# A change to a kernel

A Trainium2 kernel in raw Bass. Each change is traced through the code before it is run; then its result is given, and at the end why.

## The inputs

From the reference program:

~~~python
D_MODEL = 2048
BATCH = 1
SEQ = 256
DEPTH = 1
CHUNK = 64
N_MIXERS = 4
CONV_KERNEL = 31
LN_EPS = 1e-5
RWKV_HEAD_DIM = 64
RWKV_HEADS = D_MODEL // RWKV_HEAD_DIM
DECAY_LORA = 96
AAA_LORA = 96
GATE_LORA = 256
GN_EPS = 64e-5
SHORT_KERNEL = 3
FOX_HEAD_DIM = 128
FOX_HEADS = D_MODEL // FOX_HEAD_DIM
Q_BLOCK = 128
D_FF = 4 * D_MODEL
RMS_EPS = 1e-6
D_MIX = D_MODEL
D_POOL = D_MIX // 2
POOL_WINDOWS = (2, 4, 8, 16)
N_POOL_GROUPS = len(POOL_WINDOWS)
POOL_GROUP = D_POOL // N_POOL_GROUPS
D_ATTN = D_MIX - D_POOL
N_HEADS = 8
HEAD_DIM = D_ATTN // N_HEADS
IDX_HEADS = 16
IDX_DIM = 64
INDEXER_SCALE = (IDX_HEADS * IDX_DIM) ** -0.5
MAX_TOPK = 256
N_BUCKETS = 32
MAX_DISTANCE = 128
PEER_HEADS = 8
PEER_KEYS = 128
N_EXPERTS = PEER_KEYS * PEER_KEYS
PEER_QDIM = 256
PEER_HALF = PEER_QDIM // 2
PEER_TOPK = 16
PEER_CHUNK = 128
ALPHA = (2 * DEPTH) ** 0.25
BETA = (8 * DEPTH) ** -0.25
NEG_INF = -1e30
D_IN = sum(SPLIT_SIZES)
_drawn_inputs = setup_inputs
def setup_inputs(seed=0):
    out = dict(first_inputs(seed))
    for name, value in second_inputs(seed + 1).items():
        if name != "x":
            out[name + "_2"] = value
    return out
def setup_inputs(seed=0):
    import zlib
    import numpy as np
    out = dict(_drawn_inputs(seed))
    spreads = {}
    factors = {'norm1_g': 3.041,
     'cc_b_in': 3.117,
     'cc_ln_g': 2.944,
     'cc_ln_b': 3.298,
     'ln2_b_2': 2.79,
     'norm2_g': 3.358,
     'cc_dw_b': 3.354,
     'cc_b_out': 3.996}
    for name, (base, spread) in spreads.items():
        noise = np.random.default_rng([zlib.crc32(name.encode()), seed]).standard_normal(out[name].shape)
        drawn = base * np.exp(spread * noise) if base else spread * noise
        out[name] = __import__('jax').numpy.asarray(drawn.astype(out[name].dtype))
    for name, factor in factors.items():
        out[name] = (out[name] * factor).astype(out[name].dtype)
    return out
~~~

## The kernel

This version passes the check below. Parts that the changes do not touch are left out, as marked.

~~~python
from contextlib import ExitStack
import concourse.bass as bass
from concourse import mybir
F32 = mybir.dt.float32
F32R = mybir.dt.float32r
U32 = mybir.dt.uint32
ACT = mybir.ActivationFunctionType
ALU = mybir.AluOpType
AX = mybir.AxisListType.X
P = 128
TOK = 256
NT = TOK // P
D = 2048
# ... lines 14 to 34 left out
KEYS = 128
SLOTS = PEER_HEADS * PEER_TOPK
RING = 8
DENSE = 1344
CUTS = (0, 512, 1024, DENSE)
PIECES = len(CUTS) - 1
EARLY = CUTS[2]
REST = D - DENSE
# ... lines 43 to 46 left out
PARTS = 4
PART = TOK // 2 // PARTS
HALF = SLOTS // 2
SHARE = HALF // PARTS
# ... lines 51 to 67 left out
def build(nc, a, out):
    with ExitStack() as ctx:
        def sem(name):
            return ctx.enter_context(nc.semaphore(name))
        def at(name, offset, shape, dtype=F32):
            return nc.alloc_sbuf_tensor_at(name, [shape[0], *shape[1:]], dtype, offset=offset)
        KB = 1024
# ... lines 75 to 77 left out
        o_z = base + 128 * KB
# ... lines 79 to 137 left out
        L = (at("L0", o_z + 32 * KB, [P, HEADS, P]), at("L1", o_z + 48 * KB, [P, HEADS, TOK]))
        pT = (at("pT0", o_z + 36 * KB, [P, HEADS, P]), at("pT1", o_t, [P, 2 * HEADS, P]))
        poolw = at("poolw", o_t, [P, 4, 2, 256])
        pbuf = at("pbuf", o_t + 8 * KB, [P, 2, 2, 16 + TOK])
        vnat = at("vnat", o_t + 8 * KB, [P, NT, HEADS * P])
        qh = at("qh", o_z, [P, KT // 2, TOK])
        wq_spare = (at("wq_t", o_t, [P, 8, 512]), at("wq_z1", o_z + 8 * KB, [P, 4, 512]), at("wq_z2", o_z + 24 * KB, [P, 4, 512]))
        def query_weight(g, k):
            if g % 2 == 0:
                return raw[:, k // 4, k % 4, :]
            return wq_spare[0][:, k, :] if k < 8 else wq_spare[k // 4 - 1][:, k % 4, :]
        hnat = at("hnat", o_z + 16 * KB, [P, NT, D])
        s_sc = (at("s_sc0", o_z + 32 * KB, [P, KT, KEYS]), at("s_sc1", o_z + 40 * KB, [P, KT, KEYS]))
        o = o_z + 48 * KB
        s_wk = at("s_wk", o, [P, 4, KEYS]); o += 2 * KB
        cand = at("cand", o, [P, 2, 256]); o += 2 * KB
        cwork = at("cwork", o, [P, 2, 256]); o += 2 * KB
        onehot = at("onehot", o, [P, 2, 32, PEER_TOPK]); o += 4 * KB
        subk = at("subk", o, [P, 2, P]); o += KB
        subT = at("subT", o, [P, 2, KEYS]); o += KB
        val16 = at("val16", o, [P, 4, 16]); o += 256
        pos16 = at("pos16", o, [P, 4, 16], U32); o += 256
        posf = at("posf", o, [P, 4, 16]); o += 256
        best = at("best", o, [P, 32]); o += 128
        bpos = at("bpos", o, [P, 32], U32); o += 128
        bij = at("bij", o, [P, 2, 32], U32); o += 256
        bijf = at("bijf", o, [P, 2, 32]); o += 256
        assert o <= o_z + 64 * KB
        o = o_c + C_CAUSAL * 4
        eid = at("eid", o, [P, NT, SLOTS], U32); o += KB
        o_gate = o
        gate = at("gate", o, [P, NT, SLOTS]); o += KB
# ... lines 170 to 175 stand in the diff
        o += 32
        bn = at("bn", o, [P, NT, 5, 6]); o += 256
        fstat = at("fstat", o, [P, NT, 8]); o += 64
        assert o <= o_c + C_ALPHA * 4
# ... lines 180 to 185 stand in the diff
        stack = at("stack", o, [P, PART]); o += 128
        eid_half = at("eid_half", o, [P, HALF]); o += 256
        eidf = eid_half[:, 0:32]
        part_eid = at("part_eid", o, [P, HALF], U32); o += 256
        part_gate = at("part_gate", o_z + 16 * KB - 1536, [P, PARTS, PARTS, SHARE])
        part_coef = at("part_coef", o_z + 16 * KB - 512, [P, SLOTS])
        hpart = (at("hpart0", o_z + 32 * KB, [P, D]), at("hpart1", o_z + 48 * KB, [P, D]))
        assert o <= o_c + C_END * 4 + V_END * 4 + 5 * KB
        rows_split = at("rows_split", o_hi, [P, RING // 2, D])
        rows_act = at("rows_act", o_ah, [P, RING // 2, D])
        rows_raw = at("rows_raw", o_raw, [P, RING // 2, D])
        def row(t, j):
            if j < RING // 2:
                return rows_split[:, j, :]
            return (rows_raw if t else rows_act)[:, j - RING // 2, :]
        part_row = {**{f"s{j}": rows_split[:, j, :] for j in range(4)}, **{f"r{j}": rows_raw[:, j, :] for j in range(4)},
                    "x1": at("row_x1", o_z + 40 * KB, [P, D])[:], "x2": at("row_x2", o_z + 56 * KB, [P, D])[:],
                    "x3": at("row_x3", o_z + 16 * KB, [P, D])[:], "x4": at("row_x4", o_z + 24 * KB, [P, D])[:]}
        def last_use(name):
            return TOK // 2 + HALF + max(n for n, used in enumerate(PART_ROWS) if used == name)
        wmat = at("wmat", base, [P, NT * PARTS, KEYS, PART])
        hot = at("hot", o_z, [P, 2, 2, 4, KEYS])
# ... lines 208 to 217 stand in the diff
        vrow = [vrows_z[:, j, :] for j in range(V_ROWS)] + [at("vrow6", o_gate, [P, REST])[:],
                                                            at("vrow7", o_c + C_END * 4, [P, REST])[:]]
        v_raw = at("v_raw", o_v, [P, V_SLOTS, DENSE])
        v_lo = at("v_lo", o_v, [P, V_SLOTS, DENSE], F32R)
        gb = (at("gain", base, [P, D]), at("shift2", base + 16 * KB, [P, D]))
        y = at("y", base + 48 * KB, [P, NT, D])
        def psum(name):
            return ctx.enter_context(nc.psum_tensor(name, [P, 512], F32))
        bank = [psum(f"bank{m}") for m in range(4)]
        misc = [psum(f"misc{m}") for m in range(2)]
        late_pair = ctx.enter_context(nc.psum_tensor("late_pair", [P, 1024], F32))
        misc += [late_pair[:, 0:512], late_pair[:, 512:1024]]
        rest_sum = late_pair[:, 0:REST]
        x_banks = misc + bank[1:4] + bank[0:1]
        scratch = nc.dram_tensor("bias_rows", [HEADS * P * 384], F32).ap()
        def sems(*names):
            return [sem(n) for n in names]
        raw_in = sems(*[f"raw_in{c}" for c in range(4)])
        hi_done, lo_done = sems("hi_done", "lo_done")
        sub_used = sem("sub_used")
        bank_done = sems(*[f"bank_done{m}" for m in range(4)])
        bank_free = sems(*[f"bank_free{m}" for m in range(4)])
        passed = sem("passed")
        consts_in, cst2_in, rows_in = sems("consts_in", "cst2_in", "rows_in")
        part_in = sems(*[f"part_in{c}" for c in range(4)])
        xsq_ok, xsc_ok = sems("xsq_ok", "xsc_ok")
        xadd_ok, ssq_ok, sum_ok, proj_ok = sems("xadd_ok", "ssq_ok", "sum_ok", "proj_ok")
        vt_ps, vt_ok, x_ps, x_ok = sems("vt_ps", "vt_ok", "x_ps", "x_ok")
        rbB_ok, brow_ps, brow_ok, brow_out = sems("rbB_ok", "brow_ps", "brow_ok", "brow_out")
        conv_step, dve_step, diag_ok, taps_ps = sems("conv_step", "dve_step", "diag_ok", "taps_ps")
        rsq_ok, hidh_ok, hid_ok = sems("rsq_ok", "hidh_ok", "hid_ok")
        NORMS = ("rms1", "lnc", "rms2", "rms3", "ln1")
# ... lines 250 to 266 left out
        keyT_ps, keyT_ok, coefT_ps, coefT_ok, oh_ok, quad_ps, mat_ok = sems(
            "keyT_ps", "keyT_ok", "coefT_ps", "coefT_ok", "oh_ok", "quad_ps", "mat_ok")
# ... lines 269 to 274 left out
        vhi_ok, vlo_ok, ghi_ok, glo_ok, piece_used, vring_ok = sems(
            "vhi_ok", "vlo_ok", "ghi_ok", "glo_ok", "piece_used", "vring_ok")
# ... lines 277 to 311 left out
        def _(sp):
            def conv_chunk(c, g):
                for half in range(2):
                    sp.dma_start(raw[:, c, :, 256 * half:256 * half + 256],
                                 w_conv[bass.ds(g, 1), :, 4 * c:4 * c + 4, half, :]
                                 .rearrange("o p k n -> (o p) k n")).then_inc(raw_in[c], 16)
            def chunk(c, view, g, G):
                sp.wait_ge(lo_done, G * SUBS + (2 * c + 2 - SUBS))
                sp.dma_start(raw[:, c, :, :], view[bass.ds(g, 1), :, 4 * c:4 * c + 4, :]
                             .rearrange("o p k n -> (o p) k n")).then_inc(raw_in[c], 16)
            sp.dma_start(cst[:, 0:C_CAUSAL], a["table"][:, 0:C_CAUSAL]).then_inc(BT_in, 16)
            for half in range(2):
                cols = slice(half * D // 2, (half + 1) * D // 2)
                for t in range(NT):
                    sp.dma_start(xnat[:, t, cols], a["x"][0, t * P:(t + 1) * P, cols]).then_inc(part_in[2 * half + t], 16)
            for c in range(2):
                conv_chunk(c, 0)
            for name, col in VEC:
                v = a[name].rearrange("(r c) -> r c", c=P) if name == "final_g" else a[name][0].rearrange("(r c) -> r c", c=P)
                sp.dma_start(vecs[col % P:col % P + v.shape[0], col // P, :], v).then_inc(consts_in, 16)
            sp.dma_start(dwn[0:4 * TAPS, :], a["cc_dw"][0].rearrange("j (c n) -> (j c) n", c=4)).then_inc(rows_in, 16)
            for c in range(2, 4):
                conv_chunk(c, 0)
            sp.dma_start(cst[:, C_CAUSAL:C_END], a["table"][:, C_CAUSAL:C_END]).then_inc(cst2_in, 16)
            with sp.Fori(1, G_OUT) as g:
                for c in range(4):
                    sp.wait_ge(lo_done, g * SUBS + (2 * c + 2 - SUBS))
                    conv_chunk(c, g)
            with sp.Fori(0, 4) as g:
                for c in range(4):
                    chunk(c, w_co, g, g + G_OUT)
            with sp.Fori(0, 4) as q:
                for part, view in enumerate((w_1, w_2)):
                    with sp.Fori(0, 4) as g:
                        for c in range(4):
                            chunk(c, view[bass.ds(q, 1)].rearrange("o g p k n -> (o g) p k n"), g,
                                  q * 8 + g + (G_MLP + 4 * part))
            for i, g in enumerate(PROJ_ORDER):
                for c in range(4):
                    chunk(c, w_pr, g, G_PROJ + i)
            with sp.Fori(0, 4) as g:
                for c in range(4):
                    chunk(c, w_mx, g, g + G_MIX)
            for c in range(4):
                chunk(c, w_qr, 0, G_QRY)
            sp.wait_ge(n_var["ln1"], 1)
            sp.dma_start(wq_spare[0][:], w_qr[1, :, 0:8, :]).then_inc(wq_t_in, 16)
            for i in range(1, 3):
                sp.dma_start(wq_spare[i][:], w_qr[1, :, 4 + 4 * i:8 + 4 * i, :]).then_inc(wq_z_in, 16)
            for c in range(4):
                if c < 3:
                    sp.wait_ge(sub_used, G_QRY * 7 + (2 * c + 2))
                else:
                    sp.wait_ge(bank_done[1], G_QRY + 1)
                sp.dma_start(raw[:, c, :, :], w_qr[2, :, 4 * c:4 * c + 4, :]).then_inc(raw_in[c], 16)
            sp.wait_ge(bank_done[3], G_QRY + 2)
            sp.dma_start(wq_spare[0][:], w_qr[3, :, 0:8, :]).then_inc(wq_t_in, 16)
            for i in range(1, 3):
                sp.dma_start(wq_spare[i][:], w_qr[3, :, 4 + 4 * i:8 + 4 * i, :]).then_inc(wq_z_in, 16)
            def value_rows(i, slot):
# ... lines 372 to 378 stand in the diff
            value_rows(0, 0)
            sp.wait_ge(row_used, RING + NT * SLOTS)
            for i in range(1, V_SLOTS):
                value_rows(i, i)
            for i in range(V_SLOTS, KEYS):
                if i == KEYS - 8:
                    load_gains()
                sp.wait_ge(piece_used, PIECES * (i - V_SLOTS + 3))
                value_rows(i, i % V_SLOTS)
            for t in range(NT):
                for half in range(2):
                    cols = slice(half * D // 2, (half + 1) * D // 2)
                    sp.wait_ge(y_ok, 2 * t + half + 1)
                    sp.dma_start(out[0, t * P:(t + 1) * P, cols], y[:, t, cols]).then_inc(y_out, 16)
            sp.wait_ge(y_out, 2 * 16 * NT)
        @block.gpsimd
        def _(pool):
            def low_group(G, first, end):
                for s in range(first, end):
                    pool.wait_ge(hi_done, G * SUBS + (s + 1))
                    nc.gpsimd.tensor_tensor(w_lo[:, s % 4], raw[:, s // 2, 2 * (s % 2):2 * (s % 2) + 2, :],
                                            w_hi[:, s % 4].bitcast(F32), ALU.subtract).then_inc(lo_done, 1)
            def low_weights(first, end):
                with pool.Fori(first, end) as G:
                    low_group(G, 0, SUBS)
            def first_tap_added(G):
                pool.wait_ge(z_ok, 2 * G + 2)
                pool.wait_ge(conv_step, CONV_STEPS * G + CONV_STEPS)
                pool.sem_inc(passed, 1)
                z = Z[:, bass.ds(2 * G, 2), :]
                nc.gpsimd.tensor_tensor(z, z, first_tap[:], ALU.add).then_inc(zsum_ok, 1)
                pool.wait_ge(zsum_ok, 2 * G + 1)
                pool.sem_inc(passed, 1)
# ... lines 412 to 497 left out
        def _(pe):
# ... lines 499 to 868 left out
            pe.sem_inc(piece_used, 2 * PIECES)
# ... lines 870 to 875 left out
            def turn_weights():
                pe.wait_ge(coef_ok, 1)
                pe.wait_ge(pe_dot_ok, PE_DOT_OK + PE_LATE)
                nc.tensor.transpose(misc[2][:, 0:P], coef[:, 0, :], ident).then_inc(coefT_ps, 1)
            def alpha_tokens(t):
                for c in range(PIECES):
# ... lines 882 to 889 left out
            def to_parts(src, at_col, n):
                pe.wait_ge(half_ok, n)
                for q in range(PARTS):
# ... lines 893 to 895 left out
            def part_weights(q):
# ... lines 897 to 899 left out
                nc.tensor.matmul(misc[2][:, 0:PART], part_coef[:], stack[:], start=False, stop=True).then_inc(coefT_ps, 1)
# ... lines 901 to 939 left out
            pe.wait_ge(turned_ok, TURNED_OK + 4 * len(PE_ROWS))
            turn_keys(0)
            pe.wait_ge(row_used, RING + (SLOTS // RING - 1) * RING)
            part_tokens(0)
            pe.wait_ge(key_neg_ok, 1)
            alpha_tokens(0)
            turn_weights()
            quads(0, 8)
            to_parts(eid_half[:], 0, 1)
            quads(8, 8)
            to_parts(gate[:, 1, HALF:SLOTS], 256, 2)
            pe.wait_ge(hn_ok, 13)
            turn_keys(1)
            pe.wait_ge(keyT_ok, 1)
            part_tokens(1)
            for q in range(2):
                part_weights(q)
                part_tokens(2 + q)
                if q:
                    pe.wait_ge(half_ok, 3)
                    pe.wait_ge(hn_ok, 9 + 4 * PARTS)
                    alpha_tokens(1)
                quads(16 + 4 * q, 4)
            part_weights(2)
            pe.wait_ge(coefT_ok, PARTS)
            quads(24, 1)
            part_weights(3)
            pe.wait_ge(coefT_ok, 1 + PARTS)
            quads(25, 7)
            pe.wait_ge(mat_ok, 2 + 2 * SLOTS // 4)
            nc.tensor.transpose(misc[3][:, 0:P], coefT[:, 1, :], ident).then_inc(coefT_ps, 1)
            def products(i, c, t, stop=False):
# ... lines 972 to 983 stand in the diff
                        for t in range(NT):
                            last = products(i, c, t)
                        last.then_inc(piece_used, 1)
                    continue
                for t in range(NT):
                    for c in range(PIECES):
                        products(i, c, t, stop=True).then_inc(mixed_ok, 1)
        @block.scalar
        def _(act):
            def round_sub(G, s, raw_count):
                act.wait_ge(raw_in[s // 2], raw_count)
                if s >= 4:
                    act.wait_ge(sub_used, G * 7 + (s - 3))
                elif s == 3:
                    if not (isinstance(G, int) and G == 0):
                        act.wait_ge(bank_done[3], G)
                elif not (isinstance(G, int) and G == 0):
                    act.wait_ge(sub_used, G * 7 + (s - 2))
                nc.scalar.copy(w_hi[:, s % 4], raw[:, s // 2, 2 * (s % 2):2 * (s % 2) + 2, :]).then_inc(hi_done, 1)
            def ahead(G, now, then, last=False, middle=None, first=3):
                for s in range(first, SUBS):
                    round_sub(G, s, now)
                if middle:
                    middle()
                if not last:
                    for s in range(3):
                        round_sub(G + 1, s, then)
            def landed(G):
                return (G + 9) * 16
            def squares(n, src, first, end):
                nc.scalar.activation(T[:, first:end, :], src[:, first:end, :], ACT.Square).then_inc(n_sq[n], 1)
            def first_mean(n, ps, out):
                act.wait_ge(n_mean[n], 1)
                nc.scalar.mul(out, ps, TO_MEAN).then_inc(n_meansb[n], 1)
            def rest_of_mean(n, ps, pair):
                act.wait_ge(n_mean[n], 2)
                nc.scalar.mul(pair[:, 0, :], ps, -1.0).then_inc(n_meansb[n], 1)
                nc.scalar.activation(pair[:, 1, :], ps, ACT.Square).then_inc(n_meansb[n], 1)
# ... lines 1022 to 1024 left out
            def rms_tiles(n, g, base):
                for m in range(4):
                    k = 4 * g + m
                    act.wait_ge(n_out[n], k + 1)
                    nc.scalar.copy(A_hi[:, k, :], T[:, k, :]).then_inc(n_hi[n], 1)
# ... lines 1030 to 1038 left out
            for half in range(2):
# ... lines 1040 to 1043 left out
                if half == 0:
                    act.wait_ge(vt_ps, 1)
                    nc.scalar.copy(VT[:, 0:KT], bank[0][:, 0:KT]).then_inc(vt_ok, 1)
            act.wait_ge(warm_xeps_ok, 2)
            nc.scalar.activation(xstat[:, :, 6], xstat[:, :, 5], ACT.Sqrt).then_inc(xsq_ok, 1)
            for r in range(8):
                act.wait_ge(x_ps, r + 1)
                nc.scalar.copy(X[:, 2 * r:2 * r + 2, :], x_banks[r][:].rearrange("p (k t) -> p k t", k=2)).then_inc(x_ok, 1)
            for s in range(2):
                round_sub(0, s, 32)
            for r in range(8):
# ... lines 1055 to 1057 left out
                nc.scalar.copy(A_hi[:, 2 * r:2 * r + 2, :], T[:, 2 * r:2 * r + 2, :]).then_inc(n_hi["rms1"], 1)
# ... lines 1059 to 1077 left out
            def taps_in():
                act.wait_ge(vt_ps, 3)
                nc.scalar.copy(dwT[:, :, 0:TAPS].rearrange("p (c b) j -> p b c j", c=4),
                               misc[3][:, 0:16 * TAPS].rearrange("p (b j c) -> p b c j", b=4, c=4)).then_inc(vt_ok, 1)
            def bias_rows_out(first, end):
                for h in range(first, end):
                    act.wait_ge(brow_ps, h + 1)
                    nc.scalar.copy(brow[:, h, :], misc[h % 3][:, 0:384]).then_inc(brow_ok, 1)
# ... lines 1086 to 1088 left out
            nc.scalar.copy(VT[:, KT:V_END], misc[3][:, KT:V_END]).then_inc(vt_ok, 1)
# ... lines 1090 to 1139 left out
            for c, (first, end) in enumerate(CHUNKS):
# ... lines 1141 to 1145 left out
                nc.scalar.copy(B_hi[:, first:end, :], T[:, first:end, :]).then_inc(n_hi["lnc"], 1)
# ... lines 1147 to 1157 left out
            def fold_banks(G):
                for m in range(4):
                    act.wait_ge(bank_done[m], G + 1)
                    act.sem_inc(passed, 1)
                    nc.scalar.copy(fold[:, m, :], bank[m][:, TOK:2 * TOK]).then_inc(fold_ok, 1)
# ... lines 1163 to 1206 left out
            def keys_twice():
                nc.scalar.copy(twice[:], ident[0:IDX_DIM, 0:IDX_DIM].unsqueeze(1).broadcast_to([IDX_DIM, 2, IDX_DIM])
                               ).then_inc(wt2_ok, 1)
            def tail():
                act.wait_ge(tail_ps, 1)
                nc.scalar.copy(kw[:], misc[0][0:IDX_DIM + IDX_HEADS, 0:TOK]).then_inc(tail_ok, 1)
# ... lines 1213 to 1215 left out
                nc.scalar.copy(kidx[:], misc[2][:, 0:TOK]).then_inc(tail_ok, 1)
# ... lines 1217 to 1231 left out
            def values(i):
                for kb in range(NT):
                    act.wait_ge(v_ps, 2 * i + kb + 1)
                    nc.scalar.copy(vnat[:, kb, 512 * i:512 * i + 512], misc[2 + kb][:]).then_inc(v_ok, 1)
            def turned(b, before):
                for r in range(2 * (b + 1)):
                    act.wait_ge(pT_ps, before + r + 1)
                    nc.scalar.copy(pT[b][:, 4 * r:4 * r + 4, :], misc[r][:].rearrange("p (i q) -> p i q", i=4)
# ... lines 1240 to 1253 left out
            for p in range(2):
                act.wait_ge(pm_ok, 4 * p + 4)
                nc.scalar.copy(A_hi[:, 4 * p:4 * p + 4, :], proj[:, 4 * p:4 * p + 4, :]).then_inc(pm_hi, 1)
            values(1)
            for n, (b, i) in enumerate(((1, 0), (0, 0), (1, 1), (0, 1))):
                act.wait_ge(att_ps, n + 1)
                nc.scalar.copy(A_hi[:, 8 + 4 * i:12 + 4 * i, b * P:(b + 1) * P],
# ... lines 1261 to 1277 left out
            def query_out(g, m):
                act.wait_ge(bank_done[m], G_QRY + g + 1)
                nc.scalar.copy(qh[:, 4 * (g % 2) + m, :], bank[m][:, 0:TOK]).then_inc(bank_free[m], 1)
            def scores(src, t, first, n):
                nc.scalar.copy(s_sc[t][:, first:first + n, :], src[:, 0:n * P].rearrange("p (i k) -> p i k", i=n)
# ... lines 1283 to 1287 left out
            def head_0_out(t, m):
# ... lines 1289 to 1292 left out
                nc.scalar.copy(qh[:, m, t * P:(t + 1) * P], bank[2 * t + m][:, 0:P]
                               ).then_inc(bank_free[2 + m] if t else fq_ok, 1)
            def head_1_out(m):
                act.wait_ge(bank_done[m], G_QRY + 1)
                nc.scalar.copy(qh[:, 2 + m, :], bank[m][:, 0:TOK]).then_inc(bank_free[m], 1)
# ... lines 1298 to 1301 left out
            def tokens_out(first):
                for r in range(first, first + 4):
                    act.wait_ge(hn_ps, r + 1)
                    nc.scalar.copy(hnat[:, r // 4, 512 * (r % 4):512 * (r % 4) + 512], misc[r % 4][:]).then_inc(hn_ok, 1)
# ... lines 1306 to 1311 left out
            nc.scalar.copy(subT[:], misc[3][:, 0:2 * P].rearrange("p (i k) -> p i k", i=2)).then_inc(subT_ok, 1)
# ... lines 1313 to 1329 left out
            def hot_quad(t, r, h):
# ... lines 1331 to 1333 left out
                for k in range(2):
                    for i in range(4):
                        nc.scalar.activation(hot[:, h, k, i, :], cst[:, C_IOTA:C_IOTA + KEYS], ACT.Abs,
# ... lines 1337 to 1346 left out
            def weights_out(t, q, r, h):
                act.wait_ge(quad_ps, 2 * r + (h + 8 * q + 32 * t + 3))
                act.sem_inc(passed, 1)
                nc.scalar.copy(wmat[:, t * PARTS + q, :, bass.ds(8 * r + 4 * h, 4)].rearrange("p i n -> p n i"),
                               misc[2 + h][:].rearrange("p (n i) -> p n i", n=4)).then_inc(mat_ok, 1)
            def part_quads(t, q, more):
                with act.Fori(0, 4 if more else 3) as r:
                    for h in range(2):
                        weights_out(t, q, r, h)
                        hot_quad(t, r + (4 * q + 1), h)
                if not more:
                    for h in range(2):
                        weights_out(t, q, 3, h)
            def weigh(t, first, end):
                act.wait_ge(row_used, RING + SLOTS * t + end)
                nc.scalar.activation(gelu[:, t, first:end], dots[:, t, first:end], ACT.Gelu).then_inc(gelu_ok, 1)
            def part_gelu(q):
                weigh(1, HALF + q * SHARE, HALF + (q + 1) * SHARE)
            def part_coefT(q):
                act.wait_ge(coefT_ps, 2 + q)
                nc.scalar.copy(coefT[:, 1, q * PART:(q + 1) * PART], misc[2][:, 0:PART]).then_inc(coefT_ok, 1)
            def part_tokens_out(q):
                for c in range(4):
                    act.wait_ge(hn_ps, 8 + 4 * q + c + 1)
                    nc.scalar.copy(hpart[q % 2][:, 512 * c:512 * c + 512], (bank[2], misc[1])[c % 2][:]).then_inc(hn_ok, 1)
            def keys_out(t):
                act.wait_ge(keyT_ps, t + 1)
                nc.scalar.mul(neg_key[:], misc[t][:, 0:2 * P].rearrange("p (s n) -> p s n", s=2), -1.0).then_inc(key_neg_ok, 1)
                if t:
                    nc.scalar.copy(keyT[:], misc[t][:, 0:2 * P].rearrange("p (s n) -> p s n", s=2)).then_inc(keyT_ok, 1)
                act.wait_ge(key_neg_ok, t + 1)
            def soft(t):
                act.wait_ge(gcen_ok, t + 1)
                nc.scalar.activation(gate[:, t, :], gate[:, t, :], ACT.Exp).then_inc(gexp_ok, 1)
            def value_high(i, cols):
                if cols.start == 0:
# ... lines 1383 to 1391 stand in the diff
                for c in range(4):
                    act.wait_ge(turned_ps, TURNED_PS + 4 * n + c + 1)
                    nc.scalar.copy(rowT[:, n % 2, 512 * c:512 * c + 512], turn_banks[c][:]).then_inc(turned_ok, 1)
            for n, (r, j) in enumerate(PE_ROWS):
                if (r, j) == (SOFT_AT, 3):
                    act.wait_ge(eid_ok, CHOSEN.index((0, 3)) + 1)
                    nc.scalar.copy(pick[:].rearrange("p q (b n) -> p q b n", b=PARTS),
                                   ident.rearrange("p (q n) -> p q n", q=PARTS)
                                   .unsqueeze(2).broadcast_to([P, PARTS, PARTS, PART])).then_inc(hn_ok, 1)
                    soft(0)
                    load_table(ACT.Gelu, 6)
                row_turned_out(n)
            keys_out(0)
            part_tokens_out(0)
            act.wait_ge(pe_dot_ok, PE_DOT_OK + PE_LATE)
            weigh(0, 0, SLOTS)
            act.wait_ge(coefT_ps, 1)
            nc.scalar.copy(coefT[:, 0, :], misc[2][:, 0:P]).then_inc(coefT_ok, 1)
            act.sem_inc(mat_ok, 2)
            act.wait_ge(coefT_ok, 1)
            for h in range(2):
                hot_quad(0, 0, h)
            for q in range(3):
                part_quads(0, q, True)
            soft(1)
            load_table(ACT.Gelu, 4)
            part_quads(0, 3, False)
            keys_out(1)
            weigh(1, 0, HALF)
            act.wait_ge(eid_ok, len(CHOSEN))
            part_tokens_out(1)
            for q in range(2):
                part_gelu(q)
                part_coefT(q)
                part_tokens_out(2 + q)
                act.wait_ge(coefT_ok, 2 + q)
                for h in range(2):
                    hot_quad(1, 4 * q, h)
                part_quads(1, q, False)
            part_gelu(2)
            early, late = slice(0, EARLY), slice(EARLY, DENSE)
            act.wait_ge(row_used, RING + last_use("x2") + 1)
            value_high(0, early)
            value_high(0, late)
            part_coefT(2)
            part_gelu(3)
            for h in range(2):
                weights_out(1, 2, 0, h)
            part_coefT(3)
            for q in range(2, 4):
                with act.Fori(1 if q == 2 else 0, 4) as r:
                    for h in range(2):
# ... lines 1444 to 1456 stand in the diff
                act.wait_ge(var_ok, t + 1)
                nc.scalar.activation(fstat[:, t, 3:4], fstat[:, t, 2:3], ACT.Sqrt).then_inc(rt_ok, 1)
        @block.vector
        def _(dve):
            step = Steps(dve, dve_step)
            V = nc.vector
            def over_tiles(tile, n):
                return tile.unsqueeze(1).broadcast_to([P, n, tile.shape[1]])
            def normalise(n, src, sums, pair, scaled, low):
                def less_rest(c):
                    first, end = CHUNKS[c]
                    tiles = src[:, first:end, :]
                    step(V.tensor_tensor(tiles, tiles, over_tiles(pair[:, 0, :], end - first), ALU.add))
                dve.wait_ge(n_meansb[n], 3)
                less_rest(0)
                dve.wait_ge(n_var[n], 1)
                V.scalar_tensor_tensor(rstd[:], sums[:, 0:TOK], LN_EPS, pair[:, 1, :], ALU.add, ALU.subtract
                                       ).then_inc(n_eps[n], 1)
                less_rest(1)
                dve.wait_ge(n_root[n], 1)
                step(V.reciprocal(rstd[:], root[:]))
                scaled(0)
                scaled(1)
                for c in range(2, len(CHUNKS)):
                    less_rest(c)
                    low(c - 2)
                    scaled(c)
                for c in range(len(CHUNKS) - 2, len(CHUNKS)):
                    low(c)
            def reciprocal_root(n, ps, eps, done):
                dve.wait_ge(done, 1)
                V.tensor_scalar(rstd[:], ps[:, 0:TOK], eps, None, ALU.add).then_inc(n_eps[n], 1)
                dve.wait_ge(n_root[n], 1)
                step(V.reciprocal(rstd[:], root[:]))
            def low_part(n, c, src, hi, lo):
                first, end = CHUNKS[c]
                dve.wait_ge(n_hi[n], c + 1)
                V.tensor_tensor(lo[:, first:end, :], src[:, first:end, :], hi[:, first:end, :].bitcast(F32), ALU.subtract
                                ).then_inc(n_op[n], (end - first) // 2)
            def rms_tiles(n, g, gain, base):
# ... lines 1497 to 1500 left out
                for m in range(4):
                    k = 4 * g + m
                    dve.wait_ge(n_hi[n], k + 1)
                    V.tensor_tensor(A_lo[:, k, :], T[:, k, :], A_hi[:, k, :].bitcast(F32), ALU.subtract
# ... lines 1505 to 1533 left out
            def low_pair(r):
                dve.wait_ge(n_hi["rms1"], r + 1)
                V.tensor_tensor(A_lo[:, 2 * r:2 * r + 2, :], T[:, 2 * r:2 * r + 2, :],
                                A_hi[:, 2 * r:2 * r + 2, :].bitcast(F32), ALU.subtract).then_inc(n_op["rms1"], 1)
# ... lines 1538 to 1613 left out
            def folded(q, G, g, late):
                for m in range(4):
                    dve.wait_ge(fold_ok, q * 32 + (16 * late + 4 * g + m + 1))
                    V.tensor_tensor(sq[:, m, :], bank[m][:, 0:TOK], fold[:, m, :], ALU.add).then_inc(bank_free[m], 1)
            def mlp_in(q):
                for g in range(4):
# ... lines 1620 to 1624 left out
                    for m in range(4):
                        dve.wait_ge(rsq_ok, q * 16 + (4 * g + m + 5))
                        dve.wait_ge(hidh_ok, q * 16 + (4 * g + m + 1))
                        V.tensor_tensor(B_lo[:, 4 * g + m, :], sq[:, m, :], B_hi[:, 4 * g + m, :].bitcast(F32),
                                        ALU.subtract).then_inc(hid_ok, 1)
# ... lines 1630 to 1713 left out
            def pooled(g, src):
                v = proj[:, 2 * g:2 * g + 2, :]
                V.tensor_tensor(v, pbuf[:, src, :, 16:16 + TOK], v, ALU.subtract).then_inc(pooled_ok, 1)
# ... lines 1717 to 1726 left out
            def softmax_in(b, fills):
# ... lines 1728 to 1736 left out
                V.tensor_tensor(l, l, stat[:, 0, :].unsqueeze(2).broadcast_to([P, HEADS, nk]), ALU.subtract
# ... lines 1738 to 1752 left out
            for p in range(2):
                dve.wait_ge(pm_hi, p + 1)
                V.tensor_tensor(A_lo[:, 4 * p:4 * p + 4, :], proj[:, 4 * p:4 * p + 4, :],
                                A_hi[:, 4 * p:4 * p + 4, :].bitcast(F32), ALU.subtract).then_inc(mix_op, 2)
            for n, (b, i) in enumerate(((1, 0), (0, 0), (1, 1), (0, 1))):
                dve.wait_ge(att_hi, n + 1)
                hs = slice(8 + 4 * i, 12 + 4 * i)
                V.tensor_tensor(A_lo[:, hs, b * P:(b + 1) * P], misc[n][:].rearrange("p (i q) -> p i q", i=4),
                                A_hi[:, hs, b * P:(b + 1) * P].bitcast(F32), ALU.subtract).then_inc(att_lo, 1)
# ... lines 1762 to 1833 left out
            def experts_of(t, g, *head):
# ... lines 1835 to 1848 left out
                step(V.scalar_tensor_tensor(eidf[:, 0:16 * n], eijs[:, t, 0, mine], float(KEYS), eijs[:, t, 1, mine],
# ... lines 1850 to 1852 left out
                step(V.tensor_tensor(gate[:, t, mine].rearrange("p (h k) -> p h k", k=16), b3,
                                     b3[:, :, 0:1].broadcast_to([P, n, 16]), ALU.subtract))
# ... lines 1855 to 1894 left out
            iota = cst[:, C_IOTA:C_IOTA + KEYS]
# ... lines 1896 to 1903 left out
            def membership():
                step(V.tensor_reduce(member[:], ident.rearrange("p (b n) -> p b n", b=PARTS), AX, ALU.add), hold=False)
                step(V.tensor_reduce(stack[:], ident.rearrange("p (b n) -> p n b", b=PARTS), AX, ALU.add), hold=False)
# ... lines 1907 to 1909 left out
            def experts_to_parts():
                step(V.scalar_tensor_tensor(eid_half[:], eijs[:, 1, 0, HALF:SLOTS], float(KEYS), eijs[:, 1, 1, HALF:SLOTS],
                                            ALU.mult, ALU.add))
                dve.sem_inc(half_ok, 1)
            def of_members(col):
                return V.tensor_tensor(part_gate[:], bank[3][:, col:col + 256].rearrange("p (q b s) -> p q b s", q=PARTS, b=PARTS),
                                       member[:].unsqueeze(1).unsqueeze(3).broadcast_to([P, PARTS, PARTS, SHARE]), ALU.mult)
            def experts_in_parts():
                dve.wait_ge(half_ps, 1)
                step(of_members(0))
                step(V.tensor_reduce(eid_half[:].rearrange("p (q s) -> p q s", q=PARTS),
                                     part_gate[:].rearrange("p q b s -> p q s b"), AX, ALU.add))
                V.tensor_copy(part_eid[:], eid_half[:]).then_inc(eid_ok, 1)
            def gates_in_parts():
                dve.wait_ge(half_ps, 2)
                step(of_members(256))
                dve.sem_inc(half_ok, 1)
            def one_hots(r):
                for h in range(2):
                    q = 2 * r + (h + 32)
                    dve.wait_ge(quad_ps, q + 1)
                    V.tensor_tensor(hot[:, h, 1], iota.unsqueeze(1).broadcast_to([P, 4, KEYS]),
                                    keyT[:, 1, bass.ds(8 * r + 4 * h, 4)].unsqueeze(2)
                                    .broadcast_to([P, 4, KEYS]), ALU.is_equal).then_inc(oh_ok, 1)
                    for i in range(4):
                        V.tensor_scalar(hot[:, h, 0, i, :], iota,
                                        keyT[:, 0, bass.ds(8 * r + (4 * h + i), 1)],
                                        coefT[:, 1, bass.ds(8 * r + (4 * h + i), 1)],
                                        ALU.is_equal, ALU.mult).then_inc(oh_ok, 1)
            def coefficients(t, n):
                dve.wait_ge(gelu_ok, t + 1)
                V.tensor_tensor(coef[:, t, 0:n], gelu[:, t, 0:n], gate[:, t, 0:n], ALU.mult).then_inc(coef_ok, 1)
            def part_coefficients(q):
                dve.wait_ge(gelu_ok, 3 + q)
                dve.wait_ge(coefT_ps, 1 + q)
                mine = slice(HALF + q * SHARE, HALF + (q + 1) * SHARE)
                V.tensor_tensor(part_coef[:, HALF:SLOTS].rearrange("p (b s) -> p b s", b=PARTS), part_gate[:, q],
                                gelu[:, 1, mine].unsqueeze(1).broadcast_to([P, PARTS, SHARE]), ALU.mult).then_inc(coef_ok, 1)
            def value_low(i):
# ... lines 1949 to 1959 stand in the diff
                dve.wait_ge(row_used, N * RING + (RING + j))
                before = rest[:, t, :] if n % SLOTS == 0 else rest_sum
                after = rest[:, t, :] if n % SLOTS == SLOTS - 1 else rest_sum
                V.scalar_tensor_tensor(after, vrow[j], coef[:, t, n % SLOTS:n % SLOTS + 1],
                                       before, ALU.mult, ALU.add).then_inc(row_used, 1)
            choose(0, 0, 0)
            dve.wait_ge(hn_ok, 4)
            expert_dots(0, 0, 1)
            choose(0, 0, 1)
            expert_dots(0, 1, 1)
            choose(0, 1)
            expert_dots(0, 2, 2)
            choose_within(0, 2, 0, 4)
            choose_within(1, 0, 0, 5, 0)
            expert_dots(0, 6, 1)
            choose_within(1, 0, 0, 7, 1)
            choose_within(0, 3, 0, 8)
            dve.sem_inc(gcen_ok, 1)
            expert_dots(0, 9, 1)
            choose_within(1, 1, 0, 10)
            expert_dots(0, 11, 1)
            choose_within(1, 2, 0, 12)
            gates(0)
            expert_dots(0, 13, 3)
            dve.wait_ge(hn_ok, 8)
            expert_dots(1, 0, 1, 0, 1)
            coefficients(0, SLOTS)
            expert_dots(1, 0, 1, 1)
            expert_dots(1, 1, 1)
            choose_within(1, 3, 1, 2)
            expert_dots(1, 3, 1)
            dve.sem_inc(gcen_ok, 1)
            experts_to_parts()
            membership()
            expert_dots(1, 4, 1)
            experts_in_parts()
            expert_dots(1, 5, 3)
            gates(1)
            dve.sem_inc(half_ok, 1)
            part_dots(0, 0, SHARE)
            coefficients(1, HALF)
            part_dots(1, 0, 2)
            gates_in_parts()
            part_coefficients(0)
            part_dots(1, 2, SHARE - 2)
            part_dots(2, 0, 7)
            part_coefficients(1)
            part_dots(2, 7, SHARE - 7)
            part_dots(3, 0, SHARE - 2)
            part_coefficients(2)
            value_low(0)
            part_dots(3, SHARE - 2, 2)
            dve.wait_ge(keyT_ok, 1)
            dve.wait_ge(coefT_ok, PARTS)
            with dve.Fori(EARLY_STEPS // 2 - 16, EARLY_STEPS // 2 - 15) as r:
                one_hots(r)
            part_coefficients(3)
            with dve.Fori(EARLY_STEPS // 2 - 15, EARLY_STEPS // 2 - 12) as r:
                one_hots(r)
            dve.wait_ge(coefT_ok, 1 + PARTS)
            with dve.Fori(EARLY_STEPS // 2 - 12, 16) as r:
                one_hots(r)
            dve.wait_ge(rest_ok, 1)
            dve.wait_ge(coef_ok, 2 + PARTS)
            dve.wait_ge(coefT_ps, 2 + PARTS)
# ... lines 2025 to 2031 stand in the diff
                gathered(2 * i + 1)
            def norm_stats(t):
                f = fstat[:, t, :]
                for c in range(2):
                    cols = slice(c * REST % 512, REST if c else REST % 512)
                    step(V.bn_stats(bn[:, t, PIECES + c, :], rest[:, t, cols]), hold=False)
                for c in range(PIECES):
                    dve.wait_ge(mixed_ok, PIECES * t + c + 1)
                    step(V.bn_stats(bn[:, t, c, :], acc[t][c][:, 0:CUTS[c + 1] - CUTS[c]]), hold=c == PIECES - 1)
                step(V.bn_aggr(f[:, 0:2], bn[:, t]))
                V.tensor_scalar(f[:, 2:3], f[:, 1:2], LN_EPS, None, ALU.add).then_inc(var_ok, 1)
            acc = ((bank[0], bank[1], misc[0]), (bank[2], bank[3], misc[1]))
            def norm_out(t, half):
                f = fstat[:, t, :]
                if half == 0:
                    dve.wait_ge(rt_ok, t + 1)
                    step(V.reciprocal(f[:, 4:5], f[:, 3:4]))
                for c in range(2 * half, 2 * half + 2):
                    cols = slice(CUTS[c], CUTS[c + 1]) if c < PIECES else slice(DENSE, D)
                    src = acc[t][c][:, 0:cols.stop - cols.start] if c < PIECES else rest[:, t, :]
                    step(V.scalar_tensor_tensor(y[:, t, cols], src, f[:, 0:1], gb[0][:, cols], ALU.subtract, ALU.mult),
                         hold=c % 2)
                cols = slice(half * D // 2, (half + 1) * D // 2)
                V.scalar_tensor_tensor(y[:, t, cols], y[:, t, cols], f[:, 4:5], gb[1][:, cols],
                                       ALU.mult, ALU.add).then_inc(y_ok, 1)
            dve.wait_ge(row_used, (NT + 2) * (SLOTS // RING) * RING + RING)
            norm_stats(0)
            norm_stats(1)
            dve.wait_ge(gb_in, GAIN_IN + 32)
            for t in range(NT):
                for half in range(2):
                    norm_out(t, half)
def shape_table():
# ... lines 2065 to 2078 left out
    t[:, C_IOTA:C_IOTA + KEYS] = np.arange(KEYS)
# ... lines 2080 to 2106 left out
~~~

## The check

Each version is built for the chip and then run in the instruction-level simulator with its race detector on. The run must end, and the outputs must be finite and agree with the reference within bounds. A version can fail by a data race, a semaphore race, a deadlock, NaN or inf, wrong values, a read of memory that it has not written, or a refusal by the build. The simulator fills memory that was never written with NaN and refuses most reads of bytes that still belong to an earlier tile. The race detector takes semaphore waits and drains, with what follows from them, as order. Queue order serves between TensorE's matmuls and transposes, except in the row-tile case below; on another engine it does not order a compute instruction's write after an earlier compute instruction's read, whatever the distance. It also counts as data races, when nothing orders them, two engines on one PSUM bank and 32-partition quadrant, reads included; two matmuls from different row tiles of one tiling mode into one bank and quadrant; and two Pool instructions in which different Q7 cores both read or both write the same 16 partitions, the cores being counted from each operand's start partition. A wait on an engine's compute instruction covers its earlier compute instructions. Most reads of SBUF or PSUM bytes last written under another tensor's name are refused, padding included.

## Change 1, to the kernel above

~~~diff
--- before.py
+++ after.py
@@ -170,6 +170,7 @@
         dots = at("dots", o, [P, NT, SLOTS]); o += KB
         gelu = at("gelu", o, [P, NT, SLOTS]); o += KB
         coef = at("coef", o, [P, NT, SLOTS]); o += KB
+        o_eijs = o
         eijs = at("eijs", o, [P, NT, 2, SLOTS]); o += 2 * KB
         gsum = at("gsum", o, [P, NT, PEER_HEADS]); o += 64
         ering = at("ering", o, [P, 2, RING], U32); o += 64
@@ -180,6 +181,7 @@
         o = o_c + C_END * 4
         pick = at("pick", o, [P, PARTS, P]); o += 2 * KB
         keyT = at("keyT", o, [P, 2, P]); o += KB
+        o_coefT = o
         coefT = at("coefT", o, [P, NT, P]); o += KB
         neg_key = at("neg_key", o, [P, 2, P]); o += KB
         member = at("member", o, [P, PARTS]); o += 64
@@ -208,10 +210,10 @@
         v_bytes = DENSE * 4
         o_v = o_z + 64 * KB - (V_SLOTS + 1) * v_bytes
         v_hi = (at("v_hi0", o_v + V_SLOTS * v_bytes, [P, DENSE], F32R), at("v_hi1", o_z, [P, DENSE], F32R))
-        g_lo = at("g_lo", o_z + v_bytes, [P, 2, NT, P], F32R)
+        g_lo = (at("g_lo0", o_z + v_bytes, [P, 2, NT, P], F32R), at("g_lo1", o_eijs, [P, 2, NT, P], F32R))
         assert v_bytes + 2 * KB <= 8 * KB
         rest = at("rest", o_z + 8 * KB, [P, NT, REST])
-        g_hi = at("g_hi", o_z + 8 * KB + NT * REST * 4, [P, 2, NT, P], F32R)
+        g_hi = (at("g_hi0", o_z + 8 * KB + NT * REST * 4, [P, 2, NT, P], F32R), at("g_hi1", o_coefT, [P, 2, NT, P], F32R))
         assert 8 * KB + NT * REST * 4 <= 16 * KB - 1536 and 8 * KB + NT * REST * 4 + 2 * KB <= 16 * KB
         vrows_z = at("vrows", o_z + 16 * KB, [P, V_ROWS, REST])
         assert o_z + 16 * KB + V_ROWS * REST * 4 <= o_v and REST * 4 <= 3 * KB
@@ -372,7 +374,7 @@
                 sp.dma_start(v_raw[:, slot], w_v[i]
                              ).then_inc(v_in[slot], 16)
             def load_gains():
-                sp.wait_ge(glo_ok, KEYS // 2)
+                sp.wait_ge(glo_ok, KEYS // 4)
                 for i, name in enumerate(("ln2_g", "ln2_b")):
                     sp.dma_start(gb[i][:], a[name].broadcast_to([P, D])).then_inc(gb_in, 16)
             sp.wait_ge(row_used, RING + TOK // 2 + HALF + 3 * SHARE)
@@ -972,12 +974,12 @@
                 cols = slice(CUTS[c], CUTS[c + 1])
                 vh, vl = v_hi[i % 2][:, cols], v_lo[:, i % V_SLOTS, cols]
                 dst = acc[t][c][:, 0:CUTS[c + 1] - CUTS[c]]
-                gh, gl = g_hi[:, i % 2, t, :], g_lo[:, i % 2, t, :]
+                gh, gl = g_hi[i // 2 % 2][:, i % 2, t, :], g_lo[i // 2 % 2][:, i % 2, t, :]
                 nc.tensor.matmul(dst, gh, vh, start=False, stop=False)
                 nc.tensor.matmul(dst, gh, vl, start=False, stop=False)
                 return nc.tensor.matmul(dst, gl, vh, start=False, stop=stop)
             for i in range(KEYS):
-                pe.wait_ge(glo_ok, i + 1)
+                pe.wait_ge(glo_ok, i // 2 + 1)
                 pe.wait_ge(vlo_ok, i + 1)
                 if i < KEYS - 1:
                     for c in range(PIECES):
@@ -1383,9 +1385,10 @@
                     act.wait_ge(v_in[i % V_SLOTS], 16 * (i // V_SLOTS) + 32)
                     act.wait_ge(piece_used, PIECES * i + 2)
                 nc.scalar.copy(v_hi[i % 2][:, cols], v_raw[:, i % V_SLOTS, cols]).then_inc(vhi_ok, 1)
-            def weights_high(i):
-                act.wait_ge(piece_used, PIECES * i + 3)
-                nc.scalar.copy(g_hi[:, i % 2].rearrange("p t (q n) -> p (t q) n", q=PARTS), wmat[:, :, i, :]).then_inc(ghi_ok, 1)
+            def weights_high(pair):
+                act.wait_ge(piece_used, 2 * PIECES * max(pair, 1))
+                nc.scalar.copy(g_hi[pair % 2][:].rearrange("p k t (q n) -> p (t q) k n", q=PARTS),
+                               wmat[:, :, 2 * pair:2 * pair + 2, :]).then_inc(ghi_ok, 1)
             def row_turned_out(n):
                 if n >= 2:
                     act.wait_ge(pe_dot_ps, PE_DOT_PS + n - 1)
@@ -1444,13 +1447,11 @@
                         weights_out(1, q, r, h)
             act.wait_ge(mat_ok, 2 + 2 * SLOTS // 4)
             weights_high(0)
-            for i in range(1, 4):
+            act.wait_ge(coefT_ps, 2 + PARTS)
+            for i in range(1, KEYS):
                 value_high(i, early)
-                weights_high(i)
-                value_high(i, late)
-            for i in range(4, KEYS):
-                value_high(i, early)
-                weights_high(i)
+                if i % 2 and i < KEYS - 1:
+                    weights_high((i + 1) // 2)
                 value_high(i, late)
             load_table(ACT.Sqrt, 5)
             for t in range(NT):
@@ -1949,11 +1950,10 @@
                 dve.wait_ge(vhi_ok, 2 * i + 2)
                 V.tensor_tensor(v_lo[:, i % V_SLOTS], v_raw[:, i % V_SLOTS], v_hi[i % 2][:].bitcast(F32),
                                 ALU.subtract).then_inc(vlo_ok, 1)
-            def weights_low(i):
-                dve.wait_ge(ghi_ok, i + 1)
-                V.tensor_tensor(g_lo[:, i % 2].rearrange("p t (q n) -> p (t q) n", q=PARTS), wmat[:, :, i, :],
-                                g_hi[:, i % 2].bitcast(F32).rearrange("p t (q n) -> p (t q) n", q=PARTS),
-                                ALU.subtract).then_inc(glo_ok, 1)
+            def weights_low(pair):
+                dve.wait_ge(ghi_ok, pair + 1)
+                low, high = (g[pair % 2][:].rearrange("p k t (q n) -> p (t q) k n", q=PARTS) for g in (g_lo, g_hi))
+                V.tensor_tensor(low, wmat[:, :, 2 * pair:2 * pair + 2, :], high.bitcast(F32), ALU.subtract).then_inc(glo_ok, 1)
             def gathered(n):
                 j, N, t = n % RING, NT * rounds + n // RING, n // SLOTS
                 dve.wait_ge(row_in[j], 16 * N + 16)
@@ -2025,7 +2025,8 @@
             V.tensor_copy(coef[:, 1, :], misc[3][:, 0:P]).then_inc(coefT_ok, 1)
             dve.wait_ge(coefT_ok, 2 + PARTS)
             for i in range(KEYS):
-                weights_low(i)
+                if i % 2 == 0:
+                    weights_low(i // 2)
                 gathered(2 * i)
                 if i:
                     value_low(i)
~~~

### Trace

1. Hunks in diff order.
 - `o_eijs = o` names the start of `eijs` (2 KB).
 - `o_coefT = o` names the start of `coefT` (1 KB), which `neg_key` (1 KB) follows.
 - `g_lo` and `g_hi` become pairs of `[P, 2, NT, P]` tensors. The new ones lie at `o_eijs` and `o_coefT`.
 - `load_gains` waits for `glo_ok` at 32 instead of 64.
 - `products` selects `g_hi[i // 2 % 2]` and `g_lo[i // 2 % 2]`. PE waits for `glo_ok` at `i // 2 + 1`.
 - `weights_high(pair)` converts two keys and waits for `piece_used` at `2 * PIECES * max(pair, 1)`.
 - The ACT loop gains a wait on `coefT_ps`. It calls `weights_high` on odd `i` below 127 only.
 - `weights_low(pair)` subtracts two keys at once.
 - The DVE loop calls it on even `i`.

2. Space. Each g tensor is 2·2·128·4 = 2048 bytes. `g_lo1` covers `eijs` exactly, and `g_hi1` covers `coefT` plus `neg_key` exactly. `REST` is 2048 − 1344 = 704, or 2816 bytes. `vrow6` starts at `o_gate` and ends inside `gate`, `dots`, `gelu` (3072 bytes). `vrow7` starts at `pick` and ends inside `pick` plus `keyT` (3072 bytes). Neither reaches the new tensors.

3. Does `g_hi1` overwrite live `coefT` or `neg_key`? The printed readers are DVE's `one_hots` and PE's last transpose of `coefT[:, 1, :]`; ACT's `hot_quad` has its operand lines left out. The transpose waits for `mat_ok` at 2 + 64 = 66, which every `weights_out` feeds after its quad, and the hot matrices of those quads come from the one-hot instructions. It then increments `coefT_ps` for the sixth time: 1 from `turn_weights`, 4 from `part_weights`, 1 here. The added `act.wait_ge(coefT_ps, 2 + PARTS)` asks for 6 and stands before `weights_high(1)`. PE's waits inside `quads` are left out, but the printed chain closes this as far as it can be seen.

4. Does `g_lo1` overwrite live `eijs`? The last printed reader is `experts_to_parts`, on DVE itself, and its instruction goes through `step`. Many waited steps, such as `experts_in_parts`, come before `weights_low(1)`. No later reader of `eijs` is printed.

5. Shapes. `wmat[:, :, 2 * pair:2 * pair + 2, :]` is [P, 8, 2, 32]. The g view `p (t q) k n` has t stride 128, q stride 32 and k stride 256. t and q merge (4·32 = 128), so it is also [P, 8, 2, 32] with three free dims. `of_members` already gives a DVE tensor_tensor three free dims. All operands are SBUF, and ACT and DVE may write it. For key 5, pair 2, `products` reads side 0 and k = 1, where `weights_high(2)` put it.

6. Reuse of the g tensors. PE starts `piece_used` at 6, and each key before the last, 127, adds 3, so for these keys key j finished means 6 + 3(j + 1). Pair p overwrites pair p − 2, whose last key is 2p − 3, finished at 6p. The wait is exactly 6p. Pair 1 asks for 6, the starting value. Pair 2 asks for 12, after key 1. Pair 63 asks for 378, after key 123. DVE writes `g_lo` only after `ghi_ok` at pair + 1, an increment that follows that ACT wait. This holds.

7. `load_gains`. `wmat` holds 16 KB per (t, q) with 128 bytes a key. `gain` covers the first 8 KB of (0, 0), keys 0 to 63, and `shift2` the same keys of (0, 1). Key 63 belongs to pair 31, so `glo_ok` = 32 covers both readers. `KEYS // 4` is 32, which is right.

8. Deadlock. `weights_high(p)` runs at i = 2p − 1 and needs key 2p − 3 finished. PE needs `glo_ok` p − 1 and `vlo_ok` 2p − 2 for that key, both fed by earlier ACT and DVE trips. No cycle appears.

9. Waits removed with the old blocks. The old `weights_high(i)` ran for every i between the early and late copies and contained `act.wait_ge(piece_used, PIECES * i + 3)`. The late copy has no wait of its own: in `value_high` the waits stand under `if cols.start == 0`, and `late` starts at 1024. Did the late copy depend on the old wait? It writes `v_hi[i % 2][:, 1024:1344]`, which is piece 2 of key i − 2. PE finishes piece 2 of key i − 2 at 6 + 3(i − 1) = 3i + 3. The early copy waits for 3i + 2, enough for pieces 0 and 1 only. The old wait supplied precisely the missing count.

10. The new loop by hand.
 - i = 1: early waits 5, `weights_high(1)` waits 6, late needs 6. Covered.
 - i = 2: early waits 8 (key 0, pieces 0 and 1). `i % 2` is 0, so there is no `weights_high`. Late needs 9, and nothing asks for it.
 - i = 3: early 11, `weights_high(2)` 12, late needs 12. Covered.
 - i = 64: early 194, late needs 195. Uncovered.
 - i = 127: odd, but `i < KEYS - 1` fails. Early 383, late needs 384. Uncovered.
 
 So every even i from 2, and also 127, lacks the ninth-like count.

11. Does another wait order PE's piece 2 before ACT's late copy at i = 2? `v_in` orders a load of `v_raw`; its SP waits concern keys at least V_SLOTS back, or come before any product. `coefT_ps` at 6 precedes all products in PE order. DVE's `value_low(0)` read of `v_hi[0]` is covered, since PE waits for `vlo_ok`, but that does not cover PE's own reads. In PE order, the increment to 8 sits on the last piece 1 matmul, and the six piece 2 matmuls follow it, four reading `v_hi[0][:, 1024:1344]`. The early copy's length gives time but no order. The Trainium skill's architecture page says that engines run in parallel and synchronise only through semaphores. ACT's write and PE's read of the same bytes are therefore unordered.

12. Weighing. The g placement, pair counts, gains wait and shapes hold. The unordered write after read on `v_hi`'s late columns exists by structure on every schedule, first at i = 2. A detector that takes only waits as order should report it before any value comparison. Wrong values would need actual overlap and would come second. The forecast is a data race between ACT's `value_high(2, late)` and PE's piece 2 products of key 0.

Verdict before the run: it fails with a data race (chance of passing: 4 in 100).

### Result

The version failed with a data race.

~~~text
RaceCondition: Single-core race (core 0)
WRITE(v_hi0_155) without proper synchronization with prior op READ(v_hi0_155) which is PE instruction #10508, but this WRITE is only synchronized with PE instructions through #10502.
Prior Instruction I-10045 :  PE Matmult out=[dt.float32@misc1_set:[[512, 128], [1, 320]]] in=[dt.float32r@v_hi0_155_set+1024:[[1344, 128], [1, 320]], dt.float32r@g_lo0_157_set+128:[[512, 128], [1, 128]]] start_tensor_calc=False stop_tensor_calc=False tile_size=(128, 128) tile_position=(0, 0)  update:S[piece_used]++1
Current Instruction I-16644 : ACT TensorCopy out=[dt.float32r@v_hi0_155_set+1024:[[1344, 128], [1, 320]]] in=[dt.float32@v_raw_165_set+3712:[[6720, 128], [1, 320]]]  update:S[vhi_ok]++1
~~~

## Trying a fix

Steps 9 to 11 found it. The ACT write's `v_raw` offset 3712 is 2·1344 + 1024, so i = 2 late; the PE read's `g_lo0` offset 128 is key 0, t = 1. #10502 to #10508 spans six piece 2 matmuls. Trips without `weights_high` need the count.

~~~diff
--- before.py
+++ after.py
@@ -1453,4 +1453,6 @@
                 if i % 2 and i < KEYS - 1:
                     weights_high((i + 1) // 2)
+                else:
+                    act.wait_ge(piece_used, PIECES * i + 3)
                 value_high(i, late)
             load_table(ACT.Sqrt, 5)
~~~

Even trips and trip 127 now wait for 3i + 3, the count at which key i − 2 is finished; other odd trips already get it from `weights_high`. At i = 127 it is 384, below the final 387. No cycle arises: key i − 2 needs only conversions from earlier ACT and DVE trips. Space is unchanged. The remaining risk is a second fault around `g_hi1` or `g_lo1`, whose left-out readers are unseen; it looks small. Chance of passing: 90 in 100.

The patched version passed the check.

The pass confirms that the late copies now have their order; the patched version was not run on a chip. The patch cures the race: 3i + 3 is the count of the last piece 2 read, so nothing is over-ordered and the pairing stays whole. The printed offsets alone fix slot 2, the late columns, and k = 0 and t = 1 of `g_lo0`, but not the trip or the key; i = 2 and key 0 fit them as the first trip that lacks the count.

## Why change 1 failed

The rule is that a wait protects every later instruction on its engine that needs the count, not only the instruction that it was written for. Before the change, `act.wait_ge(piece_used, PIECES * i + 3)` in `weights_high(i)` stood between the two copies for each i from 1, and so protected the late one.

The rule comes from the code's counts and from the Trainium skill's architecture page: only semaphores order engines. A chip could multiply key 0's weights with key 2's values; the failing version was not run on one.

The trace in hindsight. Steps 9 to 11 decided it, with the removed wait and the counts 8 against 9 at i = 2, and they hold. Step 3 rested partly on left-out lines of `quads` and `hot_quad`, and step 4 on the absence of a printed later reader of `eijs`. The patched version keeps the new placements and pair counts and passes the check, which settles those doubts for the checker only.

To carry over. When a per-iteration block with a wait is moved, removed or made to run less often, list the other instructions after it on that engine that relied on its wait. Then compare the count each of them needs with what remains on an iteration that skips the block, and on the last.
